# Modulated transformer block: convolution, pooling, product-key experts, attention and feed-forwards

A Trainium2 kernel in Tile, and a series of changes to it. Each change is traced through the code, then its result is given.

The kernel keeps the activations feature-major in eight resident `X` tiles of `[P, S]` and runs one stage after another on them: a modulated convolution and pooling block, a product-key expert layer, a feed-forward, an attention mixer, and a second feed-forward with a final norm. The linear layers' weights stream in by DMA through `wraw`, are split into a float32r high and low part on ScalarE and VectorE or GpSimd, and enter TensorE as three matmuls per product through `mm3`. Norms square on ScalarE, mostly collect the squares in `Sum2`, and sum over partitions with a matmul against `ones`. The expert layer runs in numbered slots that spill gates and activations to DRAM, and a later job list reads them back beside blocks still being computed. Every buffer is a tagged pool tile, and the framework's dependency tracking and slot counts order the engines.

## The inputs

The reference program's inputs, by name, type and shape:

~~~text
x: float32 [1, 512, 1024]
c: float32 [1, 1024]
ada_w: float32 [1, 1024, 6144]
ada_b: float32 [1, 6144]
norm1_g: float32 [1, 1024]
w_in: float32 [1, 1024, 3584]
b_in: float32 [1, 3584]
pool_w: float32 [1, 4, 128, 128]
pool_scale: float32 [1, 512]
pool_up: float32 [1, 512, 1024]
dw_kernel: float32 [1, 31, 512]
dw_bias: float32 [1, 512]
conv_ln_g: float32 [1, 512]
conv_ln_b: float32 [1, 512]
conv_out: float32 [1, 512, 1024]
w_out: float32 [1, 1024, 1024]
norm2_g: float32 [1, 1024]
w_query: float32 [1, 1024, 2048]
sub_keys_1: float32 [1, 128, 128]
sub_keys_2: float32 [1, 128, 128]
expert_u: float32 [1, 16384, 1024]
expert_v: float32 [1, 16384, 1024]
final_g: float32 [1024]
ffn1_norm_2: float32 [1, 1024]
ffn1_w_gate_2: float32 [1, 1024, 2816]
ffn1_w_up_2: float32 [1, 1024, 2816]
ffn1_w_down_2: float32 [1, 2816, 1024]
mix_norm_2: float32 [1, 1024]
w_in_2: float32 [1, 1024, 3072]
lambda_q1_2: float32 [1, 64]
lambda_k1_2: float32 [1, 64]
lambda_q2_2: float32 [1, 64]
lambda_k2_2: float32 [1, 64]
subln_gain_2: float32 [1, 128]
w_out_2: float32 [1, 1024, 1024]
ffn2_norm_2: float32 [1, 1024]
ffn2_w_gate_2: float32 [1, 1024, 2816]
ffn2_w_up_2: float32 [1, 1024, 2816]
ffn2_w_down_2: float32 [1, 2816, 1024]
rel_bias_2: float32 [32, 16]
final_norm_2: float32 [1024]
~~~

## The kernel

This version passes the check below. Parts that the changes do not touch are left out, as marked.

~~~python
import math
import numpy as np
import concourse.bass as bass
from concourse import mybir
F32 = mybir.dt.float32
F32R = mybir.dt.float32r
BF16 = mybir.dt.bfloat16
I32 = mybir.dt.int32
U32 = mybir.dt.uint32
AF = mybir.ActivationFunctionType
ALU = mybir.AluOpType
AX = mybir.AxisListType
PSUM = bass.MemoryType.PSUM
DRAM = bass.MemoryType.DRAM
S = 512
D = 1024
P = 128
DC = D // P
FF = 2816
FC = FF // P
EPS = 1e-6
TD = 384
NH = 8
NE = 128
TB = 8
OB = 3
NTAP = 7
WINDOWS = (8, 15, 16, 17)
TG = 32
GI = 4
IB = 16
BPICK, BDRAIN = 1, 2
BRIDGE = 2
MASK = -1.0e30
# ... lines 35 to 38 left out
NCAND = _o
STARTS = [o + i * w for _, k, w, o in CROWS for i in range(k)]
VCOLS = {}
# ... lines 42 to 47 left out
VW = _n
def body(nc, tc, A, out, stop=None):
    from contextlib import ExitStack
    top = ExitStack()
    pool = lambda stack, name, bufs=1, **kw: stack.enter_context(
        tc.tile_pool(name=name, bufs=bufs, reuse_waits="tile", **kw))
    sqb = 2
    const = pool(top, "const")
    tmps = []
    def tmp_in(stack):
        tmps.append(pool(stack, "tmp", 2))
    class _Tmp:
        def tile(self, *a, **k):
            return tmps[-1].tile(*a, **k)
    tmp = _Tmp()
    xpool = pool(top, "xres")
    dram = pool(top, "scr", space=DRAM)
    ident = const.tile([P, P], F32, name="ident")
    ones = const.tile([P, P], F32, name="ones")
    vec = const.tile([P, VW], F32, name="vec")
    iotaf = const.tile([P, P], F32, name="iotaf")
    iotab = const.tile([P, 16], BF16, name="iotab")
    startf = const.tile([P, 32], F32, name="startf")
    starts = const.tile([P, 32], BF16, name="starts")
    eps2 = const.tile([P, 2], F32, name="eps2")
    epst = eps2[:, 0:1]
    nc.vector.memset(ones, 1.0)
    nc.vector.memset(epst, EPS)
    def col(name, c):
        o, w = VCOLS[name]
        return vec[:, o + c:o + c + 1]
    def split(hi, lo, src, lo_eng=None):
        nc.scalar.copy(hi, src)
        (lo_eng or nc.vector).tensor_sub(lo, src, hi.bitcast(F32))
    def mm3(ps, whi, wlo, ahi, alo, first, last):
        nc.tensor.matmul(ps, whi, ahi, start=first, stop=False)
        nc.tensor.matmul(ps, whi, alo, start=False, stop=False)
        nc.tensor.matmul(ps, wlo, ahi, start=False, stop=last)
    class Lin:
        def __init__(self, stack, wbufs=4, sbufs=3, psum=None, lo_engs=(None,)):
            self.lo_engs = list(lo_engs)
            self.w = pool(stack, "wraw", wbufs)
            self.s = pool(stack, "wsp", sbufs)
            self.p = psum
        def bank(self):
            return self.p.tile([P, S], F32, tag="mm", name="mm")
        def raw(self, src, kc):
            raw = self.w.tile([P, 4, 256], F32, tag="raw", name="raw")
            nc.sync.dma_start(raw[:, :kc], src)
            return raw
        def weights(self, src, kc):
            return self.split(self.raw(src, kc), kc)
        def split(self, raw, kc):
            hi = self.s.tile([P, 4, 256], F32R, tag="whi", name="whi")
            lo = self.s.tile([P, 4, 256], F32R, tag="wlo", name="wlo")
            eng = self.lo_engs[0]
            self.lo_engs = self.lo_engs[1:] + [eng]
            split(hi[:, :kc], lo[:, :kc], raw[:, :kc], eng)
            return hi, lo
        def product(self, w_ap, KC, acts, mg, k_first=0):
            ps = [self.bank() for _ in range(2)]
            for k0 in range(k_first, k_first + KC, 4):
                kc = min(4, k_first + KC - k0)
                hi, lo = self.weights(w_ap[mg, :, k0 * 256:(k0 + kc) * 256].rearrange("p (k n) -> p k n", n=256), kc)
                for k in range(kc):
                    ah, al = acts(k0 + k)
                    for j in range(2):
                        mm3(ps[j], hi[:, k, j * P:(j + 1) * P], lo[:, k, j * P:(j + 1) * P], ah, al,
                            k0 + k == k_first, k0 + k == k_first + KC - 1)
            return ps
        def __call__(self, w_ap, KC, acts, mgs, evac, k_first=0):
            for mg in mgs:
                for j, ps in enumerate(self.product(w_ap, KC, acts, mg, k_first)):
                    evac(mg * 2 + j, ps)
    def fsum(ps, chunks):
        for n, c in enumerate(chunks):
            nc.tensor.matmul(ps, ones, c, start=n == 0, stop=n == len(chunks) - 1)
        return ps
    class Sum2:
        def __init__(self, n, direct=2, eng=None):
            self.n, self.direct, self.got, self.acc, self.parts = n, direct, 0, None, []
            self.eng = eng or nc.gpsimd
        def add(self, x, scale=1.0):
            k = self.got
            self.got += 1
            t = tmp.tile([P, S], F32, tag="sq", name="sq", bufs=sqb)
            nc.scalar.activation(t, x, AF.Square, scale=scale)
            if k >= self.n - self.direct:
                self.parts.append(t)
            elif self.acc is None:
                self.acc = t
            else:
                self.eng.tensor_add(self.acc, self.acc, t)
        def total(self, bank):
            return fsum(bank, ([self.acc] if self.acc is not None else []) + self.parts)
        def rstd(self, bank, width, r=None):
            ps = self.total(bank)
            sd = tmp.tile([P, S], F32, tag="sd", name="sd", bufs=1)
            nc.scalar.activation(sd, ps, AF.Sqrt, bias=epst, scale=1.0 / width)
            if r is None:
                r = tmp.tile([P, S], F32, tag="rstd", name="rstd", bufs=1)
            nc.vector.reciprocal(r, sd)
            return r
    def shift_split(hi, lo, v, shift):
        nc.scalar.activation(hi, v, AF.Identity, bias=shift)
        nc.vector.scalar_tensor_tensor(lo, v, shift, hi.bitcast(F32), op0=ALU.add, op1=ALU.subtract)
    def pair(pl, name, c, bufs=1):
        return (pl.tile([P, S], F32R, tag=f"{name}h{c}", name=f"{name}h{c}", bufs=bufs),
                pl.tile([P, S], F32R, tag=f"{name}l{c}", name=f"{name}l{c}", bufs=bufs))
    def gains(pl, g):
        o = []
        for c in range(DC):
            hl = pair(pl, "g", c)
            nc.scalar.mul(hl[0], X[c], g(c))
            nc.vector.scalar_tensor_tensor(hl[1], X[c], g(c), hl[0].bitcast(F32), op0=ALU.mult, op1=ALU.subtract)
            o.append(hl)
        return o
    st1 = ExitStack()
    tmp_in(st1)
    adap = pool(st1, "ada", 2)
    X = [xpool.tile([P, S], F32, name=f"x{c}") for c in range(DC)]
    cb = adap.tile([P, D], F32, name="cb", bufs=1)
    adaw = {}
    mod = const.tile([P, 48], F32, name="mod")
    gs1 = const.tile([P, 8], F32, name="gs1")
    gs2 = const.tile([P, 8], F32, name="gs2")
    o_ab, o_n1, o_n2 = (VCOLS[n][0] for n in ("ada_b", "norm1_g", "norm2_g"))
    def ada_load(j, t=None):
        adaw[j] = b2.tile([P, D], F32, tag="adat", name="adat", bufs=2) if t is None else t
        nc.sync.dma_start(adaw[j], A["ada_w"][j])
    def ada(j):
        if j not in adaw:
            ada_load(j)
        t = adaw.pop(j)
        nc.vector.tensor_tensor_reduce(out=t, in0=t, in1=cb, scale=1.0, scalar=0.0, op0=ALU.mult, op1=ALU.add,
                                       accum_out=mod[:, j:j + 1])
    pmm = pool(st1, "pmm", 8, space=PSUM)
# ... lines 185 to 188 left out
    PAD = 30
    sgl = [b1.tile([P, S], F32, tag=f"yc{c}", name=f"sgl{c}") for c in range(4)]
    glu = [b1.tile([P, PAD + S], F32, tag=f"glu{c}", name=f"glu{c}") for c in range(4)]
    pch = [b1.tile([P, 16 + S], F32, tag=f"pch{c}", name=f"pch{c}") for c in range(4)]
    sg2 = [b1.tile([P, 2 * S], F32, name=f"sg{c}") for c in range(8)]
# ... lines 194 to 197 left out
    def ev_in(m, ps):
        if 8 <= m < 12:
            nc.scalar.activation(sgl[m - 8], ps, AF.Sigmoid, bias=col("b_in", m))
        elif 4 <= m < 8:
            nc.vector.scalar_tensor_tensor(glu[m - 4][:, PAD:], ps, col("b_in", m), sgl[m - 4], op0=ALU.add,
                                           op1=ALU.mult)
        elif m < 4:
            nc.scalar.activation(pch[m][:, 16:], ps, AF.Identity, bias=col("b_in", m))
        else:
            nc.scalar.activation(sg[m - 12], ps, AF.Sigmoid, bias=col("b_in", m))
    raws, whl = {}, {}
    def load(k):
        for n, j in enumerate((8 + k, k)):
            if j not in adaw:
                ada_load(j, sg2[2 * (k % 3) + n])
        raws[k] = lin.raw(A["w_in"][2:6, :, k * 256:(k + 1) * 256].rearrange("m p n -> p m n"), 4)
    def weights(k):
        whl[k] = lin.split(raws.pop(k), 4)
    def shift_gain(k):
        ada(k)
        nc.vector.tensor_add(mod[:, k:k + 9:8], mod[:, k:k + 9:8], vec[:, o_ab + k:o_ab + k + 9:8])
        nc.vector.scalar_tensor_tensor(gs1[:, k:k + 1], mod[:, 8 + k:9 + k], 1.0, vec[:, o_n1 + k:o_n1 + k + 1],
                                       op0=ALU.add, op1=ALU.mult)
# ... lines 221 to 232 left out
    invc = b1.tile([P, 4, 16], F32, name="invc")
# ... lines 234 to 249 left out
    sd = tmp.tile([P, S], F32, tag="sd", name="sd", bufs=1)
# ... lines 251 to 254 left out
    r1 = tmp.tile([P, S], F32, tag="rstd", name="rstd", bufs=1)
# ... lines 256 to 258 left out
    H = []
    for k in range(DC):
        if k + 2 < DC:
            load(k + 2)
        h = tmp.tile([P, S], F32, tag="ht", name="ht", bufs=2)
# ... lines 264 to 283 left out
    def tap(c, j):
        if j == 0:
            ycv[c] = b1.tile([P, S], F32, tag=f"yc{c}", name=f"ycv{c}")
            nc.vector.tensor_scalar(ycv[c], glu[c][:, 0:S], dw(c, 0), col("dw_bias", c), op0=ALU.mult, op1=ALU.add)
        else:
            nc.vector.scalar_tensor_tensor(ycv[c], glu[c][:, j:j + S], dw(c, j), ycv[c], op0=ALU.mult, op1=ALU.add)
# ... lines 290 to 292 left out
    PM = [None] * 4
    def window(c):
        cur = pch[c]
        for i in range(c + 1):
            nxt = b1.tile([P, 16 + S], F32, tag="pwin", name="pwin", bufs=2)
# ... lines 298 to 302 left out
        m_ = tmp.tile([P, S], F32, tag="ht", name="ht", bufs=2)
# ... lines 304 to 311 left out
    def w_load(i):
        if i < len(steps):
            mg, k0 = steps[i]
            raws[i] = lin.raw(A["w_in"][mg, :, k0 * 256:(k0 + 4) * 256].rearrange("p (k n) -> p k n", n=256), 4)
    def w_split(i):
        if i < len(steps):
            whl[i] = lin.split(raws.pop(i), 4)
# ... lines 319 to 327 left out
    for i, (mg, k0) in enumerate(steps):
# ... lines 329 to 342 left out
        if k0:
            for j in range(2):
                ev_in(mg * 2 + j, ps[j])
    for t in taps:
        tap(*t)
# ... lines 348 to 351 left out
    pw = b1.tile([P, 4, P], F32, name="pw")
    nc.sync.dma_start(pw.rearrange("p g n -> p (g n)"), A["pool_w"])
    pwh = b1.tile([P, 4, P], F32R, name="pwh")
    pwl = b1.tile([P, 4, P], F32R, name="pwl")
    split(pwh, pwl, pw)
    PG = []
    for c in range(4):
        ps = lin.bank()
        mm3(ps, pwh[:, c], pwl[:, c], PM[c][0], PM[c][1], True, True)
        hl = pair(b1, "pm", c)
        nc.scalar.mul(hl[0], ps, col("pool_scale", c))
# ... lines 363 to 365 left out
    YP = sg[:DC]
    def ada_next(n):
        for _ in range(n):
            ada(rest.pop(0))
    def pool_up(mgs):
        lin(A["pool_up"], 4, lambda k: PG[k], mgs, lambda m, ps: nc.vector.tensor_mul(YP[m], ps, sg[m]))
    ps = fsum(lin.bank(), ycv)
    ql = Sum2(4, direct=4)
    for c in range(4):
        nc.vector.scalar_tensor_tensor(ycv[c], ps, -1.0 / 512, ycv[c], op0=ALU.mult, op1=ALU.add)
        ql.add(ycv[c])
    pool_up(range(2))
    rl = ql.rstd(lin.bank(), 512)
    CV = []
    for c in range(4):
        nc.vector.tensor_mul(ycv[c], ycv[c], rl)
        t = tmp.tile([P, S], F32, tag="ht", name="ht", bufs=2)
        nc.scalar.activation(t, ycv[c], AF.Silu, scale=col("conv_ln_g", c), bias=col("conv_ln_b", c))
        hl = (b1.tile([P, S], F32R, tag=f"glu{c}", name=f"cvh{c}"),
              b1.tile([P, S], F32R, tag=f"pch{c}", name=f"cvl{c}"))
# ... lines 386 to 389 left out
    MG = [pair(b2, "mg", c) for c in range(DC)]
    def ev_conv(m, ps):
        t = tmp.tile([P, S], F32, tag="ht", name="ht", bufs=2)
        nc.vector.tensor_mul(t, ps, sg[8 + m])
        nc.vector.tensor_add(YP[m], YP[m], t)
        split(MG[m][0], MG[m][1], YP[m])
    for mg in range(4):
        lin(A["conv_out"], 4, lambda k: CV[k], (mg,), ev_conv)
        ada_next(2)
    nc.vector.tensor_add(mod[:, 16:24], mod[:, 16:24], vec[:, o_ab + 16:o_ab + 24])
    q2 = Sum2(DC)
    def ev_out(m, ps):
        nc.vector.scalar_tensor_tensor(X[m], ps, mod[:, 16 + m:17 + m], X[m], op0=ALU.mult, op1=ALU.add)
        q2.add(X[m])
    for mg in range(4):
        lin(A["w_out"], DC, lambda k: MG[k], (mg,), ev_out)
        ada_next(4)
        if mg == 2:
            nc.vector.tensor_add(mod[:, 24:40], mod[:, 24:40], vec[:, o_ab + 24:o_ab + 40])
            nc.vector.scalar_tensor_tensor(gs2, mod[:, 32:40], 1.0, vec[:, o_n2:o_n2 + 8], op0=ALU.add, op1=ALU.mult)
    r2 = q2.rstd(lin.bank(), D, const.tile([P, S], F32, tag="r2", name="r2"))
    b2s.close()
    tmps.pop()
    st1.close()
    def dump(ts):
        for c in range(DC):
            nc.sync.dma_start(out[c * P:(c + 1) * P, :], ts[c])
        top.close()
    if stop == "x1":
        return dump(X)
    NT = S // P
    GT = TD // P
    NK = NH * 16
    HALF = NE // 2
# ... lines 424 to 428 left out
    R = lambda stack, name, bufs=1, **kw: pool(stack, name, bufs, side="right", **kw)
# ... lines 430 to 433 left out
    tmp_in(wq)
    lin = Lin(wq, psum=pool(wq, "pmm", 4, space=PSUM), lo_engs=(nc.gpsimd,))
    qp = pool(wq, "qp", 3)
    keys = qp.tile([P, 2 * P], F32, name="keys", bufs=1)
    nc.sync.dma_start(keys, A["keys"])
    H2 = []
    h2t = h2p.tile([P, D], F32, name="h2t")
    for c in range(DC):
        h = tmp.tile([P, S], F32, tag="ht", name="ht", bufs=2)
        nc.vector.scalar_tensor_tensor(h, X[c], gs2[:, c:c + 1], r2, op0=ALU.mult, op1=ALU.mult)
        hl = pair(h2p, "h2", c)
        shift_split(hl[0], hl[1], h, mod[:, 24 + c:25 + c])
        H2.append(hl)
        nc.vector.tensor_scalar(h[:, TD:], h[:, TD:], mod[:, 24 + c:25 + c], None, op0=ALU.add)
        pt = psc.tile([P, P], F32, tag="aux", name="pt")
        nc.tensor.transpose(pt, h[:, TD:], ident)
        nc.scalar.copy(h2t[:, c * P:(c + 1) * P], pt)
    VV = vvp.tile([P, 2, NT, NH, 16], F32, name="VV")
    II = vvp.tile([P, 2, NT, NH, 16], U32, name="II")
    torder = [GT] + list(range(GT))
    LOWEST = -3.0e38
    def top16(pl, n, lists):
        reps = [pl.tile([P, n], F32, tag=f"rep{n}", name="rep", bufs=4) for _ in lists]
        for x, v, i in lists:
            nc.vector.max(out=v[:, :8], in_=x)
        for x, v, i in lists:
            nc.vector.max_index(out=i[:, :8], in_max=v[:, :8], in_values=x)
        for (x, v, i), r in zip(lists, reps):
            nc.vector.match_replace(out=r, in_to_replace=v[:, :8], in_values=x, imm_value=LOWEST)
        for (x, v, i), r in zip(lists, reps):
            nc.vector.max(out=v[:, 8:], in_=r)
        for (x, v, i), r in zip(lists, reps):
            nc.vector.max_index(out=i[:, 8:], in_max=v[:, 8:], in_values=r)
    def ev_q(m, ps):
        h, half = divmod(m, 2)
        q = qp.tile([P, S], F32, tag="q", name="q")
        nc.scalar.copy(q, ps)
        sp = psc.tile([P, NT, P], F32, tag="aux", name="sp")
        for t in range(NT):
            nc.tensor.matmul(sp[:, t, :], q[:, t * P:(t + 1) * P], keys[:, half * P:(half + 1) * P], start=True,
                             stop=True)
        sc = qp.tile([P, NT, P], F32, tag="scs", name="scs")
        nc.scalar.copy(sc, sp)
        top16(qp, P, [(sc[:, t, :], VV[:, half, t, h, :], II[:, half, t, h, :]) for t in torder])
# ... lines 478 to 480 left out
    I1 = h2p.tile([P, NT, NK], F32, name="I1")
    I2 = h2p.tile([P, NT, NK], F32, name="I2")
    GA = h2p.tile([P, NT, NK], F32, name="GA")
    idx = h2p.tile([P, NK], I32, name="idx")
    act = h2p.tile([P, NK], F32, name="act")
# ... lines 486 to 488 left out
    def reduce16(dst, x):
        for w in (8, 4, 2):
            nc.vector.tensor_add(x[:, :, :, :w], x[:, :, :, :w], x[:, :, :, w:2 * w])
        nc.vector.tensor_add(dst, x[:, :, :, 0], x[:, :, :, 1])
    def choose(t):
        IF = tp.tile([P, 2, NH, 16], BF16, tag="IF", name="IF")
        nc.vector.tensor_copy(IF, II[:, :, t])
        cand = tp.tile([P, NH, NCAND], F32, tag="cand", name="cand")
# ... lines 497 to 502 left out
        ts = tp.tile([P, NH, 16], F32, tag="ts", name="ts", bufs=2)
        pos = tp.tile([P, NH, 16], U32, tag="pos", name="pos", bufs=2)
# ... lines 505 to 508 left out
        ex = tp.tile([P, NH, 16], F32, tag="ex", name="ex")
        nc.vector.tensor_sub(ex, ts, ts[:, :, 0:1].to_broadcast([P, NH, 16]))
        pf = tp.tile([P, NH, 16], BF16, tag="pf", name="pf")
        nc.vector.tensor_copy(pf, pos)
        yield
        ge = tp.tile(B16, BF16, tag="ge", name="ge")
        x = tp.tile(B16, BF16, tag="x", name="x", bufs=2)
# ... lines 516 to 522 left out
        x = tp.tile(B16, BF16, tag="x", name="x", bufs=2)
        sa = tp.tile([P, NH, 16], BF16, tag="sa", name="sa")
# ... lines 525 to 528 left out
        x = tp.tile(B16, BF16, tag="x", name="x", bufs=2)
# ... lines 530 to 536 left out
        if t == GT:
            e = tp.tile([P, NK], F32, tag="ef", name="ef")
            nc.vector.scalar_tensor_tensor(e, I1[:, t], float(P), I2[:, t], op0=ALU.mult, op1=ALU.add)
            nc.vector.tensor_copy(idx, e)
        sm = tp.tile([P, NH], F32, tag="sm", name="sm")
# ... lines 542 to 546 left out
    Gsc = [dram.tile([TD // TG, P, IB * TG], F32, name=f"gsc{b}") for b in range(NE // IB)]
    gb = {}
    U = {}
    def u_load(i):
        raw = upool.tile([P, DC, P], F32, tag="uraw", name="uraw", bufs=3)
        nc.sync.dma_start(raw.rearrange("p c e -> p (c e)"), A["uT"][i])
        U[i] = [raw]
    def u_prep(i):
        hi = upool.tile([P, DC, P], F32R, tag="uhi", name="uhi", bufs=3)
        lo = upool.tile([P, DC, P], F32R, tag="ulo", name="ulo", bufs=3)
        split(hi, lo, U[i][0])
        U[i] = [hi, lo]
    def u_main(i):
        hi, lo = U[i]
        ps = pact.tile([P, TD], F32, tag="act", name="act")
        for c in range(DC):
            mm3(ps, hi[:, c], lo[:, c], H2[c][0][:, :TD], H2[c][1][:, :TD], c == 0, c == DC - 1)
        U[i] = ps
    def u_post(i, spill=False):
        g = upool.tile([P, TD], F32, tag="ga", name="ga", bufs=3)
        nc.scalar.activation(g, U[i], AF.Gelu_apprx_tanh)
        U[i] = g
        if spill:
            Asc[i] = dram.tile([P, TD], F32, name=f"asc{i}")
            nc.scalar.dma_start(Asc[i], g)
    rows = []
    todo = [("u", k) for k in range(NK)] + [("v", k) for k in range(NK)]
    LAG = 3
    def use(table, k, r):
        if table == "u":
            nc.vector.tensor_tensor_reduce(out=r, in0=r, in1=h2t, scale=1.0, scalar=0.0, op0=ALU.mult, op1=ALU.add,
                                           accum_out=act[:, k:k + 1])
            if k == NK - 1:
                nc.scalar.activation(act, act, AF.Gelu_apprx_tanh)
                nc.vector.tensor_mul(act, act, GA[:, GT])
        elif k == 0:
            nc.vector.tensor_scalar(gb["acc"], r, act[:, 0:1], None, op0=ALU.mult)
        else:
            nc.vector.scalar_tensor_tensor(gb["acc"], r, act[:, k:k + 1], gb["acc"], op0=ALU.mult, op1=ALU.add)
    def pick(n=1):
        for _ in range(n):
            if len(rows) >= LAG or (rows and not todo):
                use(*rows.pop(0))
            if todo:
                table, k = todo.pop(0)
                r = upool.tile([P, D], F32, tag="row", name="row", bufs=4)
                nc.gpsimd.indirect_dma_start(out=r, out_offset=None, in_=A[table],
                                             in_offset=bass.IndirectOffsetOnAxis(ap=idx[:, k:k + 1], axis=0))
                rows.append((table, k, r))
    pieces = []
    def gate_t(t):
        pt = pg.tile([P, 3, P], F32, tag="pt", name="pt3", bufs=1)
        for j, src in enumerate((I1, I2, GA)):
            nc.tensor.transpose(pt[:, j], src[:, t], ident)
        gb["t3"] = gp.tile([P, 3, P], F32, tag="t3", name="t3", bufs=2)
        nc.scalar.copy(gb["t3"], pt)
    def gate_rows(t, q):
# ... lines 604 to 606 left out
        ob = gp.tile([P, TB, P], F32, tag="ob", name="ob", bufs=OB)
        oa = gp.tile([P, TB, P], F32, tag="oa", name="oa", bufs=OB)
# ... lines 609 to 615 left out
    def gate_times(t, q, ob, oa, t3):
        for j in range(TB):
            k = q * TB + j
            nc.scalar.activation(oa[:, j], oa[:, j], AF.Copy, scale=t3[:, 2, k:k + 1])
        return t, q, ob, oa
    def gate_mm(t, q, ob, oa):
        g, o = divmod(t * P + q * TB, TG)
        if o == 0:
            gb["st"] = gp.tile([P, P, TG], F32, tag="st", name="st", bufs=2)
        for h in range(TB // 4):
            ps = pg.tile([P, P, 4], F32, tag="pg", name="pg", bufs=5)
            for j in range(4):
                nc.tensor.matmul(ps[:, :, j], ob[:, 4 * h + j], oa[:, 4 * h + j], start=True, stop=True)
            nc.scalar.copy(gb["st"][:, :, o + 4 * h:o + 4 * h + 4], ps)
        if o + TB == TG:
            for b in range(NE // IB):
                pieces.append((Gsc[b][g], gb["st"][:, b * IB:(b + 1) * IB].rearrange("p i t -> p (i t)")))
    def piece(n):
        for _ in range(min(n, len(pieces))):
            nc.sync.dma_start(*pieces.pop(0))
# ... lines 636 to 643 left out
    def slot(dve=None, after=None, picks=0, drain=1):
        nonlocal ui
        i = ui
        ui += 1
        if i + 3 < NE:
            u_load(i + 3)
        u_prep(i + 2)
        r = dve() if dve else None
        u_main(i)
        if after:
            after()
        u_post(i, True)
        piece(drain)
        pick(picks)
        return r
# ... lines 659 to 665 left out
    while nu < len(units) or made or ready:
        csteps = 2 * (n + 1) // 3 if n < 21 else min(28, 14 + (n - 20) // 3)
        want = max(0, (n - 20) * 2 // 3) if n < 62 else 28 + (n - 62)
        old, ready = ready, []
        eqs, made = made, []
        def dve():
            nonlocal nu, steps
            while steps < csteps:
                next(gens[steps // 7], None)
                steps += 1
            while nu < min(want, len(units), max(0, steps // 7 - 1) * (P // TB)):
                made.append(gate_rows(*units[nu]))
                nu += 1
            ready.extend(gate_times(*e) for e in eqs)
        def after():
            for o in old:
                gate_mm(*o)
        slot(dve, after, 1 if n > 20 or n > 10 and n % 3 == 2 else 0, 2)
        n += 1
    while pieces:
        slot(picks=BPICK, drain=BDRAIN)
    gs.close()
    tk.close()
    vvs.close()
    vs = ExitStack()
    vp = R(vs, "v", 2)
    pv = pool(vs, "pv", 1, space=PSUM)
    gb["acc"] = gacc = vp.tile([P, D], F32, name="gacc", bufs=1)
    ps = [pv.tile([P, S], F32, name=f"pv{c}") for c in range(2 * GT)]
    V, VG = {}, {}
    nv = 0
    def v_load(i):
        raw = vp.tile([P, D], F32, tag="vraw", name="vraw", bufs=4)
        nc.sync.dma_start(raw, A["v"][i * P:(i + 1) * P, :])
        a = None
        kind = "s" if i in Asc else "d"
        if (kind, i // GI) not in VG:
            for k in [k for k in VG if k[0] == kind]:
                del VG[k]
            vg = VG[kind, i // GI] = vp.tile([P, TD // TG, GI, TG], F32, tag=f"vg{kind}", name="vg", bufs=2)
            o = i // GI * GI % IB * TG
            nc.sync.dma_start(vg.rearrange("p g i t -> p g (i t)"),
                              Gsc[i // IB][:, :, o:o + GI * TG].rearrange("g p n -> p g n"))
        g = VG[kind, i // GI][:, :, i % GI]
        if i in Asc:
            a = vp.tile([P, TD], F32, tag="va", name="va", bufs=4)
            nc.sync.dma_start(a, Asc[i])
        V[i] = raw, g, a
    def v_prep(i):
        raw, g, a = V[i]
        if a is None:
            a = U.pop(i)
        hi = vp.tile([P, D], F32R, tag="vhi", name="vhi")
        lo = vp.tile([P, D], F32R, tag="vlo", name="vlo")
        nc.scalar.copy(hi, raw)
        at = a.rearrange("p (g t) -> p g t", t=TG)
        nc.vector.tensor_mul(at, at, g)
        ch = vp.tile([P, TD], F32R, tag="ch", name="ch")
        cl = vp.tile([P, TD], F32R, tag="cl", name="cl")
        nc.scalar.copy(ch, a)
        nc.vector.tensor_sub(lo, raw, hi.bitcast(F32))
        nc.vector.tensor_sub(cl, a, ch.bitcast(F32))
        V[i] = hi, lo, ch, cl
    def v_main(i):
        nonlocal nv
        hi, lo, ch, cl = V.pop(i)
        for t in range(GT):
            for s2 in range(2):
                mm3(ps[2 * t + s2], ch[:, t * P:(t + 1) * P], cl[:, t * P:(t + 1) * P],
                    hi[:, s2 * S:(s2 + 1) * S], lo[:, s2 * S:(s2 + 1) * S], nv == 0, nv == NE - 1)
        nv += 1
    while (ui + BRIDGE) % GI:
        slot(picks=BPICK)
    direct = list(range(ui + BRIDGE, NE))
    spilled = list(range(ui + BRIDGE))
    jobs = [("U", direct[0])]
    nd = len(direct)
    for n in range(nd):
        if n + 1 < nd:
            jobs.append(("U", direct[n + 1]))
        m = len(spilled) // (nd - n)
        jobs += [("V", spilled.pop(0)) for _ in range(m)]
        jobs.append(("V", direct[n]))
    load = {"U": u_load, "V": v_load}
    prep = {"U": u_prep, "V": v_prep}
    main = {"U": u_main, "V": v_main}
    loaded = {("U", i) for i in range(NE) if i in U or i < ui + BRIDGE + 3}
    prepped = {("U", ui + BRIDGE), ("U", ui + BRIDGE + 1)}
    AHEAD = 4
    def do_load(j):
        if j < len(jobs) and jobs[j] not in loaded:
            loaded.add(jobs[j])
            load[jobs[j][0]](jobs[j][1])
    slot(picks=BPICK)
    for j in range(AHEAD):
        do_load(j)
    for _ in range(BRIDGE - 1):
        slot(picks=BPICK)
    todo0 = len(todo) + len(rows)
    for j, (kind, i) in enumerate(jobs):
        do_load(j + AHEAD)
        if j == 0 and jobs[0] not in prepped:
            prep[kind](i)
        if j + 1 < len(jobs) and jobs[j + 1] not in prepped:
            prep[jobs[j + 1][0]](jobs[j + 1][1])
        main[kind](i)
        if kind == "U":
            u_post(i)
        left = todo0 - todo0 * (j + 1) // (len(jobs) - 4)
# ... lines 775 to 779 left out
    acc = [vp.tile([P, D], F32, name=f"acc{t}", bufs=1) for t in range(GT)] + [gacc]
    for t in range(GT):
        nc.scalar.copy(acc[t][:, :S], ps[2 * t])
        nc.vector.tensor_copy(acc[t][:, S:], ps[2 * t + 1])
    for c in range(DC):
        pt = pv.tile([P, S], F32, tag=f"pv{c % 4}", name="ptr")
        for t in range(NT):
            nc.tensor.transpose(pt[:, t * P:(t + 1) * P], acc[t][:, c * P:(c + 1) * P], ident)
        nc.vector.scalar_tensor_tensor(X[c], pt, mod[:, 40 + c:41 + c], X[c], op0=ALU.mult, op1=ALU.add)
    vs.close()
    up.close()
    ep.close()
    if stop == "x2":
        return dump(X)
    sqb = 3
    st2 = ExitStack()
    tmp_in(st2)
# ... lines 797 to 801 left out
    def finish():
        st2.close()
        return dump(X)
    gg = mp.tile([P, DC], F32, name="gg")
    o_f, o_g1 = VCOLS["final_g"][0], VCOLS["ffn1_norm_2"][0]
    nc.vector.tensor_mul(gg, vec[:, o_f:o_f + DC], vec[:, o_g1:o_g1 + DC])
    hs = gains(gpool, lambda c: gg[:, c:c + 1])
    def sbank():
        return pat.tile([P, S], F32, tag="s", name="sum", bufs=2)
    r3 = mp.tile([P, S], F32, name="r3")
    squares = {}
    def square_two(fp):
        for name in "lh":
            for c in range(DC):
                q = fp.tile([P, S], F32, tag=f"hd{name}{FC - 1 - c}", name="sq")
                nc.scalar.activation(q, X[c], AF.Square, scale=col("final_g", c) if name == "l" else 1.0)
                if c:
                    nc.vector.tensor_add(squares[name], squares[name], q)
                else:
                    squares[name] = q
    def rstd_two():
        p3 = fsum(sbank(), [squares["h"]])
        sq = tmp.tile([P, S], F32, tag="sd", name="sd", bufs=1)
        nc.vector.tensor_scalar(sq, p3, EPS, EPS * EPS * D, op0=ALU.mult, op1=ALU.add)
        nc.vector.tensor_add(sq, sq, fsum(sbank(), [squares["l"]]))
        nc.scalar.activation(sq, sq, AF.Sqrt, scale=1.0 / D)
        r = tmp.tile([P, S], F32, tag="rstd", name="rstd", bufs=1)
        nc.vector.reciprocal(r, sq)
        squares["p"] = p3
        return r
    def scale_x():
        sd3 = tmp.tile([P, S], F32, tag="ht", name="sd3", bufs=2)
        nc.scalar.activation(sd3, squares["p"], AF.Sqrt, bias=epst, scale=1.0 / D)
        nc.vector.reciprocal(r3, sd3)
        for c in range(DC):
            nc.vector.scalar_tensor_tensor(X[c], X[c], col("final_g", c), r3, op0=ALU.mult, op1=ALU.mult)
    Rd = dram.tile([16, 640], F32, name="rd")
    lam = mp.tile([P, 4], F32, name="lam")
    sub = mp.tile([P, 1], F32, name="sub")
    def mixer_inputs():
        bs = ExitStack()
        bp = R(bs, "bias")
        rb = bp.tile([32, 16], F32, name="rb")
        oh = bp.tile([32, 640], F32, name="oh")
        bc = bp.tile([16, 640], F32, name="bc")
        nc.sync.dma_start(rb, A["rel_bias"])
        nc.sync.dma_start(oh, A["bucket"])
        nc.sync.dma_start(bc, A["mult"])
        for o, n in ((0, 512), (512, 128)):
            ps = lin.bank()
            nc.tensor.matmul(ps[:16, :n], rb, oh[:, o:o + n], start=True, stop=True)
            nc.vector.tensor_add(bc[:, o:o + n], bc[:, o:o + n], ps[:16, :n])
        nc.sync.dma_start(Rd, bc)
        lt = bp.tile([P, 4, 64], F32, name="lt")
        nc.sync.dma_start(lt.rearrange("p a b -> p (a b)"),
                          bass.AP(tensor=A["lams"].tensor, offset=A["lams"].offset, ap=[[0, P], [1, 256]]))
        for j in range(2):
            nc.vector.tensor_tensor_reduce(out=lt[:, 2 * j], in0=lt[:, 2 * j], in1=lt[:, 2 * j + 1], scale=1.0, scalar=0.0,
                                           op0=ALU.mult, op1=ALU.add, accum_out=lam[:, j:j + 1])
        nc.scalar.activation(lam[:, 0:2], lam[:, 0:2], AF.Exp)
# ... lines 862 to 866 left out
    def ffn(i, hs, rstd, before=None, then=None):
        fs = ExitStack()
        fp = R(fs, "ffn")
        hid = [None] * FC
        sl = {}
        if before:
            before(fp)
        def ev_g(m, ps):
            sl[m] = fp.tile([P, S], F32, tag="sl", name="sl", bufs=3)
            nc.vector.tensor_mul(sl[m], ps, r)
            nc.scalar.activation(sl[m], sl[m], AF.Silu)
        def ev_u(m, ps):
            t = tmp.tile([P, S], F32, tag="ht", name="ht", bufs=2)
            nc.vector.tensor_mul(t, ps, r)
            nc.vector.tensor_mul(t, t, sl.pop(m))
            hid[m] = pair(fp, "hd", m)
            split(hid[m][0], hid[m][1], t)
        r = None
        for j in range(FF // 256):
            pg_ = lin.product(A[f"ffn{i}_w_gate_2"], DC, lambda k: hs[k], j)
            r = r or rstd()
            pu_ = lin.product(A[f"ffn{i}_w_up_2"], DC, lambda k: hs[k], j)
            for n in range(2):
                ev_g(2 * j + n, pg_[n])
            for n in range(2):
                ev_u(2 * j + n, pu_[n])
            if j == 0 and then:
                then()
            if j == 4 and then:
                mixer_inputs()
        q = Sum2(DC, direct=0 if i == 1 else 2)
        def ev_d(m, ps):
            nc.vector.scalar_tensor_tensor(X[m], ps, 0.5, X[m], op0=ALU.mult, op1=ALU.add)
            q.add(X[m])
        lin(A[f"ffn{i}_w_down_2"], FC, lambda k: hid[k], range(4), ev_d)
        fs.close()
        return q
    q = ffn(1, hs, rstd_two, square_two, scale_x)
    if stop == "f1":
        return finish()
    ms = ExitStack()
    ap_ = R(ms, "attn", 3)
    M = gains(gpool, lambda c: col("mix_norm_2", c))
    QK = {}
    def ev_qk(m, ps):
        QK[m] = ap_.tile([P, S], F32, name=f"qk{m}", bufs=1)
        if m // 4 in (0, 3):
            tiles = lambda x: x.rearrange("p (t q) -> p t q", q=P)
            nc.vector.scalar_tensor_tensor(tiles(QK[m])[:, :, ::-1], tiles(ps), 0.125, tiles(r), op0=ALU.mult, op1=ALU.mult)
        else:
            nc.vector.tensor_mul(QK[m], ps, r)
    VT = [ap_.tile([P, D], F32, name=f"vt{t}", bufs=1) for t in range(NT)]
    def lin_qk(mg):
        lin(A["w_in_2"], DC, lambda k: M[k], (mg,), ev_qk)
    def lin_v(mg, o):
        ps = [lin.bank() for _ in range(NT)]
        for k0 in range(0, DC, 4):
            hi, lo = lin.weights(A["w_in_2"][mg, :, k0 * 256:(k0 + 4) * 256].rearrange("p (k n) -> p k n", n=256), 4)
            for k in range(4):
                ah, al = M[k0 + k]
                for t in range(NT):
                    sl_ = slice(t * P, (t + 1) * P)
                    mm3(ps[t][:, :256], ah[:, sl_], al[:, sl_], hi[:, k], lo[:, k], k0 + k == 0, k0 + k == DC - 1)
        for t in range(NT):
            nc.scalar.mul(VT[t][:, o:o + 256], ps[t][:, :256], rT[:, t:t + 1])
    O = [None] * DC
    def scores(qt, kt, r0, m, i):
        n = (i + 1) * P
        ps = pat.tile([P, S], F32, tag="s", name="s", bufs=2)
        nc.tensor.matmul(ps[:, :n], qt[r0:r0 + 64, i * P:(i + 1) * P], kt[r0:r0 + 64, :n], start=True, stop=True)
        s_ = ap_.tile([P, S], F32, tag="s", name="s_", bufs=4)
        st_ = ap_.tile([P, 4], F32, tag="st", name="st_", bufs=8)
        nc.vector.tensor_tensor_reduce(out=s_[:, :n], in0=ps[:, :n], in1=strips[m][:, 384 - i * P:384 - i * P + n],
                                       scale=1.0, scalar=-3.0e38, op0=ALU.add, op1=ALU.max, accum_out=st_[:, 0:1])
        nc.vector.tensor_scalar(st_[:, 1:2], st_[:, 0:1], -1.0, None, op0=ALU.mult)
        nc.scalar.activation(s_[:, :n], s_[:, :n], AF.Exp, bias=st_[:, 1:2], accum_out=st_[:, 2:3])
        nc.vector.reciprocal(st_[:, 3:4], st_[:, 2:3])
        return s_, st_[:, 3:4]
    def strip(m):
        strips[m] = ap_.tile([P, S], F32, tag="strip", name="strip", bufs=3)
        nc.sync.dma_start(strips[m], bass.AP(tensor=Rd.tensor, offset=Rd.offset + m * 640, ap=[[1, P], [1, S]]))
    strips = {}
    def probs_t(a, i, at):
        n = i + 1
        ps = pat.tile([P, S], F32, tag="t", name="pT")
        for k in range(n):
            nc.tensor.transpose(ps[:, k * P:(k + 1) * P], a[:, k * P:(k + 1) * P], ident)
        nc.scalar.copy(at[:, :n, i * P:(i + 1) * P], ps[:, :n * P].rearrange("p (k q) -> p k q", k=n))
    def pv_mm(ps, rows, at, c0, w):
        for k in range(NT):
            nc.tensor.matmul(ps[rows, k * P:].rearrange("p (t q) -> p t q", q=P), VT[k][:, c0:c0 + w],
                             at[:, k, k * P:].rearrange("p (t q) -> p t q", q=P)[:, :, ::-1], start=k == 0,
                             stop=k == NT - 1, skip_group_check=True)
    def diff_head(h):
        strip(2 * h)
        strip(2 * h + 1)
        at = ap_.tile([P, NT, S], F32, tag="at", name="at", bufs=2)
# ... lines 964 to 970 left out
        ps = pat.tile([P, S], F32, tag="o", name="o")
        pv_mm(ps, slice(0, P), at, h * P, P)
        o = ap_.tile([P, S], F32, tag="o", name="o", bufs=2)
# ... lines 974 to 976 left out
        ro = qo.rstd(pat.tile([P, S], F32, tag="o", name="fs"), P)
# ... lines 978 to 980 left out
    def dil_pair(j):
        ps = pat.tile([P, S], F32, tag="o", name="o")
        for s2 in range(2):
            h = 2 * j + s2
            strip(8 + h)
            at = ap_.tile([P, NT, S], F32, tag="at", name="at", bufs=2)
# ... lines 987 to 996 left out
    r = q.rstd(sbank(), D)
    pss.append(lin.product(A["w_in_2"], DC, lambda k: M[k], 1))
    rT = ap_.tile([P, NT], F32, name="rT", bufs=1)
    for m in range(4):
        ev_qk(m, pss[m // 2][m % 2])
    for mg in range(2, 4):
        lin_qk(mg)
    ps = sbank()
    for t in range(NT):
        nc.tensor.transpose(ps[:, t * P:(t + 1) * P], r[:, t * P:(t + 1) * P], ident)
    nc.vector.tensor_copy(rT, ps[:, ::P])
    lin_v(4, 0)
# ... lines 1009 to 1015 left out
    def ev_o(m, ps):
        nc.vector.tensor_add(X[m], X[m], ps)
    def ev_o2(m, ps):
        nc.vector.tensor_add(X[m], X[m], ps)
        q.add(X[m])
    for j in range(4):
        dil_pair(j)
        lin(A["w_out_2"], 4, lambda k: O[k], (j,), ev_o)
    lin(A["w_out_2"], 4, lambda k: O[k], range(4), ev_o2, k_first=4)
    ms.close()
    if stop == "mix":
        return finish()
    hs = gains(gpool, lambda c: col("ffn2_norm_2", c))
    qm = q
    q = ffn(2, hs, lambda: qm.rstd(sbank(), D))
    if stop == "f2":
        return finish()
    r = q.rstd(lin.bank(), D)
    for c in range(DC):
        nc.vector.scalar_tensor_tensor(X[c], X[c], col("final_norm_2", c), r, op0=ALU.mult, op1=ALU.mult)
    finish()
def layout(inputs):
    g = {k: np.asarray(v) for k, v in inputs.items()}
    cc = np.ascontiguousarray
    def w256(w):
        K, M = w.shape
        return cc(w.reshape(K // P, P, M // 256, 256).transpose(2, 1, 0, 3)).reshape(M // 256, P, K // P * 256)
    def cols(v):
        return v.reshape(-1, P).T
    a = {}
    a["xT"] = cc(g["x"][0].T.reshape(DC, P, S).transpose(1, 0, 2)).reshape(P, DC * S)
# ... lines 1047 to 1049 left out
    for name in VCOLS:
        if name == "dw_kernel":
            k = g[name][0]
            vs.append(cc(k.T.reshape(4, P, 31).transpose(1, 0, 2)).reshape(P, 124))
        else:
            vs.append(cols(g[name].reshape(-1)))
    a["vec"] = cc(np.concatenate(vs, axis=1))
# ... lines 1057 to 1065 left out
    a["lams"] = cc(np.concatenate([g[n].reshape(1, 64) for n in ("lambda_q1_2", "lambda_k1_2", "lambda_q2_2",
                                                                "lambda_k2_2")], axis=1))
    a["ident"] = np.eye(P, dtype=np.float32)
    a["starts"] = np.array([STARTS + [b - c for b, c in zip(STARTS, [0] + STARTS[:-1])]], np.float32)
    t = np.arange(16)
# ... lines 1071 to 1078 left out
    a["mult"] = np.concatenate([np.tile(md, (8, 1)), np.tile(ml, (8, 1))]).astype(np.float32)
    a["invc"] = np.stack([1.0 / np.minimum(t + 1, w) for w in (2, 4, 8, 16)]).astype(np.float32).reshape(1, 64)
    return a
_INS = ['x', 'c', 'ada_w', 'ada_b', 'norm1_g', 'w_in', 'b_in', 'pool_w', 'pool_scale', 'pool_up', 'dw_kernel', 'dw_bias',
# ... lines 1083 to 1086 left out
def kernel(**inputs):
# ... lines 1088 to 1092 left out
    for name, a in layout({n: inputs[n] for n in _INS}).items():
        arrays[f"in_{name}_dram"] = a
        args[name] = nc.dram_tensor(f"in_{name}_dram", a.shape, mybir.dt.from_np(a.dtype), kind="ExternalInput").ap()
    out = nc.dram_tensor("out_0_dram", (D, S), F32, kind="ExternalOutput").ap()
# ... lines 1097 to 1102 left out
~~~

## The check

Each version is built for the chip and then run in the instruction-level simulator with its race detector on. The run must end, and the outputs must be finite and agree with the reference within bounds. A version can fail by a data race (a PSUM bank conflict among them), a semaphore race, a deadlock, NaN or inf, wrong values, a read of memory that it has not written, or a refusal by the build. The simulator fills memory that was never written with NaN and refuses most reads of bytes that still belong to an earlier tile. Tile gives a tile its slot at its first write; tiles of one tag take their slots in the order in which the code first writes them, while other ready work may be reordered; a deadlock over slots is found when the kernel is built.

## Change 1, to the kernel above

~~~diff
--- before.py
+++ after.py
@@ -139,7 +139,9 @@
             else:
                 self.eng.tensor_add(self.acc, self.acc, t)
         def total(self, bank):
-            return fsum(bank, ([self.acc] if self.acc is not None else []) + self.parts)
+            return fsum(bank, self.chunks())
+        def chunks(self):
+            return ([self.acc] if self.acc is not None else []) + self.parts
         def rstd(self, bank, width, r=None):
             ps = self.total(bank)
             sd = tmp.tile([P, S], F32, tag="sd", name="sd", bufs=1)
@@ -148,6 +150,26 @@
                 r = tmp.tile([P, S], F32, tag="rstd", name="rstd", bufs=1)
             nc.vector.reciprocal(r, sd)
             return r
+    def rstd_wide(bank, chunks, width, r):
+        ps = bank()
+        nt = S // P
+        for t in range(nt):
+            for n, c in enumerate(chunks):
+                nc.tensor.matmul(ps[:, t:t + 1], c[:, t * P:(t + 1) * P], ones[:, 0:1], start=n == 0,
+                                 stop=n == len(chunks) - 1)
+        r4 = tmp.tile([P, 2 * nt], F32, tag="r4", name="r4", bufs=1)
+        nc.scalar.activation(r4[:, :nt], ps[:, :nt], AF.Sqrt, bias=epst, scale=1.0 / width)
+        nc.vector.reciprocal(r4[:, nt:], r4[:, :nt])
+        wide = bank()
+        for t in range(nt):
+            nc.tensor.matmul(wide[:, t * P:(t + 1) * P], r4[:, nt + t:nt + t + 1].to_broadcast([P, P]), ident,
+                             start=True, stop=True)
+        if r is None:
+            return wide
+        nc.scalar.copy(r, wide)
+        return r
+    def load_sqrt():
+        nc.scalar.activation(eps2[:, 1:2], epst, AF.Sqrt, bias=epst, scale=0.0)
     def shift_split(hi, lo, v, shift):
         nc.scalar.activation(hi, v, AF.Identity, bias=shift)
         nc.vector.scalar_tensor_tensor(lo, v, shift, hi.bitcast(F32), op0=ALU.add, op1=ALU.subtract)
@@ -375,7 +397,7 @@
         nc.vector.scalar_tensor_tensor(ycv[c], ps, -1.0 / 512, ycv[c], op0=ALU.mult, op1=ALU.add)
         ql.add(ycv[c])
     pool_up(range(2))
-    rl = ql.rstd(lin.bank(), 512)
+    rl = rstd_wide(lin.bank, ql.chunks(), 512, tmp.tile([P, S], F32, tag="rstd", name="rstd", bufs=1))
     CV = []
     for c in range(4):
         nc.vector.tensor_mul(ycv[c], ycv[c], rl)
@@ -402,12 +424,14 @@
         nc.vector.scalar_tensor_tensor(X[m], ps, mod[:, 16 + m:17 + m], X[m], op0=ALU.mult, op1=ALU.add)
         q2.add(X[m])
     for mg in range(4):
+        if mg == 3:
+            load_sqrt()
         lin(A["w_out"], DC, lambda k: MG[k], (mg,), ev_out)
         ada_next(4)
         if mg == 2:
             nc.vector.tensor_add(mod[:, 24:40], mod[:, 24:40], vec[:, o_ab + 24:o_ab + 40])
             nc.vector.scalar_tensor_tensor(gs2, mod[:, 32:40], 1.0, vec[:, o_n2:o_n2 + 8], op0=ALU.add, op1=ALU.mult)
-    r2 = q2.rstd(lin.bank(), D, const.tile([P, S], F32, tag="r2", name="r2"))
+    r2 = rstd_wide(lin.bank, q2.chunks(), D, const.tile([P, S], F32, tag="r2", name="r2"))
     b2s.close()
     tmps.pop()
     st1.close()
@@ -898,7 +922,10 @@
         def ev_d(m, ps):
             nc.vector.scalar_tensor_tensor(X[m], ps, 0.5, X[m], op0=ALU.mult, op1=ALU.add)
             q.add(X[m])
-        lin(A[f"ffn{i}_w_down_2"], FC, lambda k: hid[k], range(4), ev_d)
+        lin(A[f"ffn{i}_w_down_2"], FC, lambda k: hid[k], range(3), ev_d)
+        if i == 2:
+            load_sqrt()
+        lin(A[f"ffn{i}_w_down_2"], FC, lambda k: hid[k], (3,), ev_d)
         fs.close()
         return q
     q = ffn(1, hs, rstd_two, square_two, scale_x)
@@ -1030,7 +1057,7 @@
     q = ffn(2, hs, lambda: qm.rstd(sbank(), D))
     if stop == "f2":
         return finish()
-    r = q.rstd(lin.bank(), D)
+    r = rstd_wide(lin.bank, q.chunks(), D, None)
     for c in range(DC):
         nc.vector.scalar_tensor_tensor(X[c], X[c], col("final_norm_2", c), r, op0=ALU.mult, op1=ALU.mult)
     finish()
~~~

The change adds `rstd_wide`, which sums column blocks and broadcasts the result by matmul, uses it for `rl`, `r2` and the final `r`, and adds `load_sqrt` calls. Two things are to be checked: whether the `sq` slots can hold all chunks of `ql` and `q2` until `rstd_wide` last reads each, and whether finished columns of `ps` survive later `start=True` matmuls in that bank.

`ql = Sum2(4, direct=4)` makes `k >= self.n - self.direct` true from `k = 0`, so `chunks()` returns four `sq` tiles. Their `bufs=sqb` is 2 here; `sqb = 3` comes only before `st2`. In `rstd_wide` the loop over `t` encloses the loop over `chunks`, so each chunk is read four times, last at `t = 3`.

The first two squares hold both slots, and the third waits for one. A slot is released only after a `t = 3` matmul. That matmul follows the `t = 0` matmul on the third chunk, because writes into the one bank of `ps` keep code order. The `t = 0` matmul needs the third square, which closes the circle. `rl` is never made, and the `conv_out` products that need `CV` stall behind it. `q2` repeats the fault with three chunks on two slots, but stands later in the code.

Each column's group in `ps` ends before the next `start=True`. The Trainium skill's PSUM page says that this clears written-bits and not data, so finished columns survive. The slots alone stop the build.

Verdict: it deadlocks.

Result: the version deadlocked.

~~~text
DeadlockException: Deadlock detected!
Tile sq_1415 (needed by I-1416, InstActivation from kernel.py::134) is waiting for a slot of tag 'sq' (without tag= or offset=, a tile's tag is its name) of pool 'tmp' (bufs=2); all of that tag's slots are held by sq_1409, sq_1412.
Tile whi_1703 (needed by I-1705, InstTensorCopy from kernel.py::80) is waiting for a slot of tag 'whi' (without tag= or offset=, a tile's tag is its name) of pool 'wsp' (bufs=3); all of that tag's slots are held by whi_1547, whi_1581, whi_1655.
Tile raw_1876 (needed by I-1877, InstDMACopy from kernel.py::96) is waiting for a slot of tag 'raw' (without tag= or offset=, a tile's tag is its name) of pool 'wraw' (bufs=4); all of that tag's slots are held by raw_1701, raw_1749, raw_1797, raw_1846.
[cut]
~~~

## Change 2, to the kernel above

~~~diff
--- before.py
+++ after.py
@@ -51,7 +51,7 @@
     top = ExitStack()
     pool = lambda stack, name, bufs=1, **kw: stack.enter_context(
         tc.tile_pool(name=name, bufs=bufs, reuse_waits="tile", **kw))
-    sqb = 2
+    sqb = 3
     const = pool(top, "const")
     tmps = []
     def tmp_in(stack):
@@ -139,7 +139,9 @@
             else:
                 self.eng.tensor_add(self.acc, self.acc, t)
         def total(self, bank):
-            return fsum(bank, ([self.acc] if self.acc is not None else []) + self.parts)
+            return fsum(bank, self.chunks())
+        def chunks(self):
+            return ([self.acc] if self.acc is not None else []) + self.parts
         def rstd(self, bank, width, r=None):
             ps = self.total(bank)
             sd = tmp.tile([P, S], F32, tag="sd", name="sd", bufs=1)
@@ -148,6 +150,26 @@
                 r = tmp.tile([P, S], F32, tag="rstd", name="rstd", bufs=1)
             nc.vector.reciprocal(r, sd)
             return r
+    def rstd_wide(bank, chunks, width, r):
+        ps = bank()
+        nt = S // P
+        for t in range(nt):
+            for n, c in enumerate(chunks):
+                nc.tensor.matmul(ps[:, t:t + 1], c[:, t * P:(t + 1) * P], ones[:, 0:1], start=n == 0,
+                                 stop=n == len(chunks) - 1)
+        r4 = tmp.tile([P, 2 * nt], F32, tag="r4", name="r4", bufs=1)
+        nc.scalar.activation(r4[:, :nt], ps[:, :nt], AF.Sqrt, bias=epst, scale=1.0 / width)
+        nc.vector.reciprocal(r4[:, nt:], r4[:, :nt])
+        wide = bank()
+        for t in range(nt):
+            nc.tensor.matmul(wide[:, t * P:(t + 1) * P], r4[:, nt + t:nt + t + 1].to_broadcast([P, P]), ident,
+                             start=True, stop=True)
+        if r is None:
+            return wide
+        nc.scalar.copy(r, wide)
+        return r
+    def load_sqrt():
+        nc.scalar.activation(eps2[:, 1:2], epst, AF.Sqrt, bias=epst, scale=0.0)
     def shift_split(hi, lo, v, shift):
         nc.scalar.activation(hi, v, AF.Identity, bias=shift)
         nc.vector.scalar_tensor_tensor(lo, v, shift, hi.bitcast(F32), op0=ALU.add, op1=ALU.subtract)
@@ -375,7 +397,7 @@
         nc.vector.scalar_tensor_tensor(ycv[c], ps, -1.0 / 512, ycv[c], op0=ALU.mult, op1=ALU.add)
         ql.add(ycv[c])
     pool_up(range(2))
-    rl = ql.rstd(lin.bank(), 512)
+    rl = rstd_wide(lin.bank, ql.chunks(), 512, tmp.tile([P, S], F32, tag="rstd", name="rstd", bufs=1))
     CV = []
     for c in range(4):
         nc.vector.tensor_mul(ycv[c], ycv[c], rl)
@@ -402,12 +424,14 @@
         nc.vector.scalar_tensor_tensor(X[m], ps, mod[:, 16 + m:17 + m], X[m], op0=ALU.mult, op1=ALU.add)
         q2.add(X[m])
     for mg in range(4):
+        if mg == 3:
+            load_sqrt()
         lin(A["w_out"], DC, lambda k: MG[k], (mg,), ev_out)
         ada_next(4)
         if mg == 2:
             nc.vector.tensor_add(mod[:, 24:40], mod[:, 24:40], vec[:, o_ab + 24:o_ab + 40])
             nc.vector.scalar_tensor_tensor(gs2, mod[:, 32:40], 1.0, vec[:, o_n2:o_n2 + 8], op0=ALU.add, op1=ALU.mult)
-    r2 = q2.rstd(lin.bank(), D, const.tile([P, S], F32, tag="r2", name="r2"))
+    r2 = rstd_wide(lin.bank, q2.chunks(), D, const.tile([P, S], F32, tag="r2", name="r2"))
     b2s.close()
     tmps.pop()
     st1.close()
@@ -898,7 +922,10 @@
         def ev_d(m, ps):
             nc.vector.scalar_tensor_tensor(X[m], ps, 0.5, X[m], op0=ALU.mult, op1=ALU.add)
             q.add(X[m])
-        lin(A[f"ffn{i}_w_down_2"], FC, lambda k: hid[k], range(4), ev_d)
+        lin(A[f"ffn{i}_w_down_2"], FC, lambda k: hid[k], range(3), ev_d)
+        if i == 2:
+            load_sqrt()
+        lin(A[f"ffn{i}_w_down_2"], FC, lambda k: hid[k], (3,), ev_d)
         fs.close()
         return q
     q = ffn(1, hs, rstd_two, square_two, scale_x)
@@ -1030,7 +1057,7 @@
     q = ffn(2, hs, lambda: qm.rstd(sbank(), D))
     if stop == "f2":
         return finish()
-    r = q.rstd(lin.bank(), D)
+    r = rstd_wide(lin.bank, q.chunks(), D, None)
     for c in range(DC):
         nc.vector.scalar_tensor_tensor(X[c], X[c], col("final_norm_2", c), r, op0=ALU.mult, op1=ALU.mult)
     finish()
~~~

The change sets the initial `sqb` to 3, adds `rstd_wide` for `rl`, `r2` and the final `r`, and issues `load_sqrt` before the last output groups. Two things are to be checked: whether the pools open during `st1` fit in SBUF with the `sq` slots so counted, and whether those slots can hold every chunk of `ql` until `rstd_wide` last reads it.

Tag `sq` now has three slots of `[P, S]` F32, 2,048 bytes per partition each, one more than in the kernel above, and `r4` adds `[P, 8]`, 32 bytes. The growth is 2,080 bytes, against about 208 KiB usable per partition by the Trainium skill's SBUF page. What it brings is one slot, and the outcome turns on that count.

`ql = Sum2(4, direct=4)` puts all four squares into `parts`, so `ql.chunks()` has four `sq` tiles. `rstd_wide` reads them with `t` outside and `chunks` inside: at `t = 0` it wants chunks 0 to 3, and chunk 0 is read again at `t = 1`, 2 and 3.

Squares 0, 1 and 2 take the three slots. Square 3 waits for one of them. The earliest release follows chunk 0's matmul at `t = 3`. That matmul writes the same bank of `ps` as the `t = 0` matmul on chunk 3 and stays behind it in code order. The `t = 0` matmul needs square 3. Four tiles must be live on three slots, so `rl` and every product on `CV` wait forever.

Verdict: it deadlocks.

Result: the version deadlocked.

~~~text
DeadlockException: Deadlock detected!
Tile sq_1418 (needed by I-1419, InstActivation from kernel.py::134) is waiting for a slot of tag 'sq' (without tag= or offset=, a tile's tag is its name) of pool 'tmp' (bufs=3); all of that tag's slots are held by sq_1409, sq_1412, sq_1415.
Tile whi_1703 (needed by I-1705, InstTensorCopy from kernel.py::80) is waiting for a slot of tag 'whi' (without tag= or offset=, a tile's tag is its name) of pool 'wsp' (bufs=3); all of that tag's slots are held by whi_1547, whi_1581, whi_1655.
Tile raw_1876 (needed by I-1877, InstDMACopy from kernel.py::96) is waiting for a slot of tag 'raw' (without tag= or offset=, a tile's tag is its name) of pool 'wraw' (bufs=4); all of that tag's slots are held by raw_1701, raw_1749, raw_1797, raw_1846.
[cut]
~~~

## Change 3, to the kernel above

~~~diff
--- before.py
+++ after.py
@@ -699,14 +699,12 @@
         nc.sync.dma_start(raw, A["v"][i * P:(i + 1) * P, :])
         a = None
         kind = "s" if i in Asc else "d"
-        if (kind, i // GI) not in VG:
-            for k in [k for k in VG if k[0] == kind]:
-                del VG[k]
-            vg = VG[kind, i // GI] = vp.tile([P, TD // TG, GI, TG], F32, tag=f"vg{kind}", name="vg", bufs=2)
-            o = i // GI * GI % IB * TG
-            nc.sync.dma_start(vg.rearrange("p g i t -> p g (i t)"),
-                              Gsc[i // IB][:, :, o:o + GI * TG].rearrange("g p n -> p g n"))
-        g = VG[kind, i // GI][:, :, i % GI]
+        if i % 2 == 0:
+            VG[kind] = vp.tile([P, TD // TG, 2, TG], F32, tag=f"vg{kind}", name="vg", bufs=2 + (kind == "s"))
+            o = i % IB * TG
+            nc.sync.dma_start(VG[kind].rearrange("p g i t -> p g (i t)"),
+                              Gsc[i // IB][:, :, o:o + 2 * TG].rearrange("g p n -> p g n"))
+        g = VG[kind][:, :, i % 2]
         if i in Asc:
             a = vp.tile([P, TD], F32, tag="va", name="va", bufs=4)
             nc.sync.dma_start(a, Asc[i])
@@ -723,7 +721,7 @@
         ch = vp.tile([P, TD], F32R, tag="ch", name="ch")
         cl = vp.tile([P, TD], F32R, tag="cl", name="cl")
         nc.scalar.copy(ch, a)
-        nc.vector.tensor_sub(lo, raw, hi.bitcast(F32))
+        (nc.gpsimd if i % 2 else nc.vector).tensor_sub(lo, raw, hi.bitcast(F32))
         nc.vector.tensor_sub(cl, a, ch.bitcast(F32))
         V[i] = hi, lo, ch, cl
     def v_main(i):
@@ -734,7 +732,7 @@
                 mm3(ps[2 * t + s2], ch[:, t * P:(t + 1) * P], cl[:, t * P:(t + 1) * P],
                     hi[:, s2 * S:(s2 + 1) * S], lo[:, s2 * S:(s2 + 1) * S], nv == 0, nv == NE - 1)
         nv += 1
-    while (ui + BRIDGE) % GI:
+    if (ui + BRIDGE) % 2:
         slot(picks=BPICK)
     direct = list(range(ui + BRIDGE, NE))
     spilled = list(range(ui + BRIDGE))
~~~

The change loads `vg` tiles in pairs of blocks, with three buffers for spilled ones, aligns the direct range to two, and puts odd blocks' `lo` subtraction on `nc.gpsimd`. Two things are to be checked: whether each `g` from `VG[kind]` covers its block for the order in `jobs`, and whether the `vg` slots are freed without a circular wait under `AHEAD` loading.

Call `ui + BRIDGE` after `if (ui + BRIDGE) % 2:` F; it is even. `spilled` is 0 to F-1 and `direct` is F to 127, each entering `jobs` in ascending order, and `do_load` follows `jobs`. The loads before the last bridge slot reach at most spilled blocks 0 and 1, so `i in Asc` gives kind `s` exactly to spilled blocks. Within a kind an odd `i` follows `i - 1`, whose tile starts at that even block's own `i % IB * TG`, at most 448, and spans 64 of 512 columns. `VG[kind][:, :, i % 2]` therefore selects block `i`.

At the load of job `j + 4`, preps have reached job `j`, so at most four V jobs are unprepped. Four consecutive spilled blocks touch at most three pairs, for three slots. U jobs separate all direct jobs except the last two, so four jobs hold at most three direct blocks, which touch two pairs, for two slots.

A slot's last reader is the `tensor_mul` of its odd block, whose inputs are loaded or computed earlier in the code, so no load waits on itself. The GpSimd subtraction touches only SBUF tiles and waits for `nc.scalar.copy(hi, raw)`.

Verdict: it passes the check.

Result: the version passed the check.

## Change 4, to the kernel above

~~~diff
--- before.py
+++ after.py
@@ -139,7 +139,9 @@
             else:
                 self.eng.tensor_add(self.acc, self.acc, t)
         def total(self, bank):
-            return fsum(bank, ([self.acc] if self.acc is not None else []) + self.parts)
+            return fsum(bank, self.chunks())
+        def chunks(self):
+            return ([self.acc] if self.acc is not None else []) + self.parts
         def rstd(self, bank, width, r=None):
             ps = self.total(bank)
             sd = tmp.tile([P, S], F32, tag="sd", name="sd", bufs=1)
@@ -148,6 +150,26 @@
                 r = tmp.tile([P, S], F32, tag="rstd", name="rstd", bufs=1)
             nc.vector.reciprocal(r, sd)
             return r
+    def rstd_wide(bank, chunks, width, r):
+        ps = bank()
+        nt = S // P
+        for t in range(nt):
+            for n, c in enumerate(chunks):
+                nc.tensor.matmul(ps[:, t:t + 1], c[:, t * P:(t + 1) * P], ones[:, 0:1], start=n == 0,
+                                 stop=n == len(chunks) - 1)
+        r4 = tmp.tile([P, 2 * nt], F32, tag="r4", name="r4", bufs=1)
+        nc.scalar.activation(r4[:, :nt], ps[:, :nt], AF.Sqrt, bias=epst, scale=1.0 / width)
+        nc.vector.reciprocal(r4[:, nt:], r4[:, :nt])
+        wide = bank()
+        for t in range(nt):
+            nc.tensor.matmul(wide[:, t * P:(t + 1) * P], r4[:, nt + t:nt + t + 1].to_broadcast([P, P]), ident,
+                             start=True, stop=True)
+        if r is None:
+            return wide
+        nc.scalar.copy(r, wide)
+        return r
+    def load_sqrt():
+        nc.scalar.activation(eps2[:, 1:2], epst, AF.Sqrt, bias=epst, scale=0.0)
     def shift_split(hi, lo, v, shift):
         nc.scalar.activation(hi, v, AF.Identity, bias=shift)
         nc.vector.scalar_tensor_tensor(lo, v, shift, hi.bitcast(F32), op0=ALU.add, op1=ALU.subtract)
@@ -402,12 +424,14 @@
         nc.vector.scalar_tensor_tensor(X[m], ps, mod[:, 16 + m:17 + m], X[m], op0=ALU.mult, op1=ALU.add)
         q2.add(X[m])
     for mg in range(4):
+        if mg == 3:
+            load_sqrt()
         lin(A["w_out"], DC, lambda k: MG[k], (mg,), ev_out)
         ada_next(4)
         if mg == 2:
             nc.vector.tensor_add(mod[:, 24:40], mod[:, 24:40], vec[:, o_ab + 24:o_ab + 40])
             nc.vector.scalar_tensor_tensor(gs2, mod[:, 32:40], 1.0, vec[:, o_n2:o_n2 + 8], op0=ALU.add, op1=ALU.mult)
-    r2 = q2.rstd(lin.bank(), D, const.tile([P, S], F32, tag="r2", name="r2"))
+    r2 = rstd_wide(lin.bank, q2.chunks(), D, const.tile([P, S], F32, tag="r2", name="r2"))
     b2s.close()
     tmps.pop()
     st1.close()
@@ -898,7 +922,10 @@
         def ev_d(m, ps):
             nc.vector.scalar_tensor_tensor(X[m], ps, 0.5, X[m], op0=ALU.mult, op1=ALU.add)
             q.add(X[m])
-        lin(A[f"ffn{i}_w_down_2"], FC, lambda k: hid[k], range(4), ev_d)
+        lin(A[f"ffn{i}_w_down_2"], FC, lambda k: hid[k], range(3), ev_d)
+        if i == 2:
+            load_sqrt()
+        lin(A[f"ffn{i}_w_down_2"], FC, lambda k: hid[k], (3,), ev_d)
         fs.close()
         return q
     q = ffn(1, hs, rstd_two, square_two, scale_x)
@@ -1030,7 +1057,7 @@
     q = ffn(2, hs, lambda: qm.rstd(sbank(), D))
     if stop == "f2":
         return finish()
-    r = q.rstd(lin.bank(), D)
+    r = rstd_wide(lin.bank, q.chunks(), D, None)
     for c in range(DC):
         nc.vector.scalar_tensor_tensor(X[c], X[c], col("final_norm_2", c), r, op0=ALU.mult, op1=ALU.mult)
     finish()
~~~

The change adds `rstd_wide`, which sums column blocks and broadcasts by matmul, for `r2` and the final `r`, leaves `rl` on `ql.rstd`, and adds `load_sqrt` calls. Two things are to be checked: whether the final `r`, left in the PSUM tile `wide`, stays valid for all its readers, and whether the `sq` slots can hold all chunks of `q2` until `rstd_wide` last reads each.

`rstd_wide(lin.bank, q.chunks(), D, None)` returns `wide`, a `[P, S]` F32 tile that fills one 2 KiB bank. Its readers are the eight final `scalar_tensor_tensor` calls. No PSUM tile is written after it, and `finish()` closes `st2` behind them. `r` is their only PSUM tensor input, and the Trainium skill's PSUM page allows VectorE one. The final `r` stays valid.

`q2 = Sum2(DC)` has `n = 8` and `direct = 2`: square 0 becomes `acc`, squares 1 to 5 are added into it and released, and squares 6 and 7 go to `parts`. `chunks()` thus holds three `sq` tiles, while `sqb` is still 2 in `st1`.

`acc` and square 6 hold both slots, and square 7 waits for one. `rstd_wide` reads every chunk once per `t`, so both slots are released only after `t = 3` matmuls. Those follow the `t = 0` matmul on square 7 in the same bank of `ps`, kept in code order, and that matmul needs square 7. The circle is closed: `r2` is never produced, `H2` cannot be built, and the query products behind it keep their `whi` and `raw` slots.

Verdict: it deadlocks.

Result: the version deadlocked.

~~~text
DeadlockException: Deadlock detected!
Tile whi_2461 (needed by I-2463, InstTensorCopy from kernel.py::80) is waiting for a slot of tag 'whi' (without tag= or offset=, a tile's tag is its name) of pool 'wsp' (bufs=3); all of that tag's slots are held by whi_2303, whi_2333, whi_2431.
Tile raw_2715 (needed by I-2716, InstDMACopy from kernel.py::96) is waiting for a slot of tag 'raw' (without tag= or offset=, a tile's tag is its name) of pool 'wraw' (bufs=4); all of that tag's slots are held by raw_2459, raw_2557, raw_2587, raw_2685.
Tile sq_2140 (needed by I-2141, InstActivation from kernel.py::134) is waiting for a slot of tag 'sq' (without tag= or offset=, a tile's tag is its name) of pool 'tmp' (bufs=2); all of that tag's slots are held by sq_1889, sq_2137.
[cut]
~~~
